# A change to a kernel

A Trainium2 kernel in Tile for eight cores. Each change is traced through the code before it is run; then its result is given, and at the end why.

## The inputs

From the reference program:

~~~python
D_MODEL = 1024
BATCH = 1
SEQ = 256
DEPTH = 1
D_PLE = 256
D_ATTN = D_MODEL // 2
HEAD_DIM = 64
N_ATTN_HEADS = D_ATTN // HEAD_DIM
D_POOL = D_MODEL - D_ATTN
POOL_WINDOWS = (2, 4, 8, 16)
N_POOL_GROUPS = len(POOL_WINDOWS)
POOL_GROUP_DIM = D_POOL // N_POOL_GROUPS
D_MIX = D_ATTN + D_POOL
D_IN_PROJ = 3 * D_ATTN + D_POOL
MOBA_BLOCK = 256
MOBA_TOPK = 3
Q_CHUNK = 64
REL_BUCKETS = 32
REL_MAX_DIST = 128
N_EXPERT_GROUPS = 4
EXPERTS_PER_GROUP = 8
D_EXPERT = 512
TOP_K_INNER = 2
RMS_EPS = 1e-6
kernel_name = "hymba_moba_pool_hiermoe_block"
_drawn_inputs = setup_float32
def setup_float32(seed: int = 0) -> dict:
    key = jax.random.key(0)
    ks = jax.random.split(key, 24)
    f32 = jnp.float32
    nrm = lambda k, shape, s: jax.random.normal(k, shape, f32) * s
    L, G, E = DEPTH, N_EXPERT_GROUPS, EXPERTS_PER_GROUP
    return {
        "x": nrm(ks[0], (BATCH, SEQ, D_MODEL), 1.0),
        "p": nrm(ks[1], (DEPTH, BATCH, SEQ, D_PLE), 1.0),
        "g_mix": 1.0 + nrm(ks[2], (L, D_MODEL), 0.05),
        "w_in": nrm(ks[3], (L, D_MODEL, D_IN_PROJ), D_MODEL ** -0.5),
        "w_pool": nrm(ks[4], (L, N_POOL_GROUPS, POOL_GROUP_DIM, POOL_GROUP_DIM), POOL_GROUP_DIM ** -0.5),
        "pool_scale": 1.0 + nrm(ks[5], (L, D_POOL), 0.1),
        "w_out": nrm(ks[6], (L, D_MIX, D_MODEL), D_MIX ** -0.5),
        "rel_bias": nrm(ks[7], (REL_BUCKETS, N_ATTN_HEADS), 0.5),
        "g_ffn": 1.0 + nrm(ks[8], (L, D_MODEL), 0.05),
        "w_r1": nrm(ks[9], (L, D_MODEL, G), D_MODEL ** -0.5),
        "b_r1": nrm(ks[10], (L, G), 0.01),
        "w_r2": nrm(ks[11], (L, G, D_MODEL, E), D_MODEL ** -0.5),
        "b_r2": nrm(ks[12], (L, G, E), 0.01),
        "w_gate": nrm(ks[13], (L, G, E, D_MODEL, D_EXPERT), D_MODEL ** -0.5),
        "w_up": nrm(ks[14], (L, G, E, D_MODEL, D_EXPERT), D_MODEL ** -0.5),
        "w_down": nrm(ks[15], (L, G, E, D_EXPERT, D_MODEL), D_EXPERT ** -0.5),
        "g_ple": 1.0 + nrm(ks[16], (L, D_MODEL), 0.05),
        "w_ple_proj": nrm(ks[17], (L, D_PLE, D_MODEL), D_PLE ** -0.5),
        "w_ple_gate": nrm(ks[18], (L, D_MODEL, D_MODEL), D_MODEL ** -0.5),
        "g_final": 1.0 + nrm(ks[19], (D_MODEL,), 0.05),
    }
def setup_float32(seed=0):
    import zlib
    import numpy as np
    out = dict(_drawn_inputs(seed))
    spreads = {}
    factors = {'b_r1': 8.0, 'b_r2': 3.13, 'g_ple': 7.163}
    for name, (base, spread) in spreads.items():
        noise = np.random.default_rng([zlib.crc32(name.encode()), seed]).standard_normal(out[name].shape)
        drawn = base * np.exp(spread * noise) if base else spread * noise
        out[name] = __import__('jax').numpy.asarray(drawn.astype(out[name].dtype))
    for name, factor in factors.items():
        out[name] = (out[name] * factor).astype(out[name].dtype)
    return out
def setup_inputs():
    return {k: jnp.asarray(v).astype(jnp.bfloat16) for k, v in setup_float32(0).items()}
~~~

## The kernel

This version passes the check below. Parts that the changes do not touch are left out, as marked.

~~~python
from contextlib import ExitStack
import numpy as np
import ml_dtypes
import concourse.bass as bass
import concourse.tile as tile
from concourse import mybir
BF = mybir.dt.bfloat16
F32 = mybir.dt.float32
ALU = mybir.AluOpType
ACT = mybir.ActivationFunctionType
AX = mybir.AxisListType
GROUPS = [list(range(8))]
ALL = ("core_a", "core_b", "hbm")
EPS = 1e-6
NEG = -1e30
CAP = 64
DEPTH = 6
def input_shard_spec():
    return {
        "w_ple_proj": (None, None, ALL),
        "w_pool": (None, ("core_a", "core_b"), "hbm", None),
        "pool_scale": (None, ("core_a", "core_b")),
        "rel_bias": (None, ALL),
        "w_gate": (None, None, ALL, None, None),
        "w_up": (None, None, ALL, None, None),
        "w_down": (None, None, ALL, None, None),
    }
def _rel_bucket(n):
    n = np.maximum(n, 0)
    nf = np.maximum(n, 1).astype(np.float32)
    large = 16 + (np.log(nf / np.float32(16)) / np.float32(np.log(8.0)) * 16).astype(np.int32)
    return np.where(n < 16, n, np.minimum(large, 31))
def _tables():
    bf = ml_dtypes.bfloat16
    oh = np.zeros((33, 512), np.float32)
    dist = 255 - np.arange(512)
    bk = _rel_bucket(dist)
    for n in range(512):
        oh[bk[n] if dist[n] >= 0 else 32, n] = 1.0
    band = np.zeros((4, 128, 2, 256), np.float32)
    pos = lambda tok: (tok % 2) * 128 + tok // 2
    for g, w in enumerate((2, 4, 8, 16)):
        for to in range(256):
            lo = max(to + 1 - w, 0)
            for ti in range(lo, to + 1):
                band[g, ti // 2, ti % 2, pos(to)] += 1.0 / (to + 1 - lo)
            band[g, to // 2, to % 2, pos(to)] -= 1.0
    p = np.arange(128)
    cb = np.zeros((128, 256), np.float32)
    for b in range(2):
        for a in range(16):
            cb[a::16, 32 * b + 2 * a + b] = 1.0
    cb[:, 64:128] = np.arange(64) - 256
    cb[:, 128:256] = (p[:, None] % 32 == p[None, :] % 32) / 1024.0
    return oh.astype(bf), band.reshape(512, 512).astype(bf), cb.astype(bf)
def kernel(tc, ins, outs):
    nc = tc.nc
    oh_np, band_np, cb_np = _tables()
    oh_d = nc.inline_tensor(oh_np, name="c_onehot")
    band_d = nc.inline_tensor(band_np, name="c_band")
    cb_d = nc.inline_tensor(cb_np, name="c_bf")
    x_d, out_d = ins["x"], outs[0]
    ET = mybir.EngineType
    ET_ALL = [ET.PE, ET.Activation, ET.DVE, ET.SP, ET.Pool]
    with (
        tc.sbuf_pool(name="sb", bufs=1) as sb,
        tc.psum_pool(name="ps", bufs=7) as pp,
# ... lines 68 to 70 left out
    ):
        def T(shape, dt=BF, name=None, tag=None):
            return sb.tile(shape, dt, name=name, tag=tag or name)
        def PS(name, dt=F32):
            n = 512 if dt == F32 else 1024
            return pp.tile([128, n], dt, name=name, tag="ps")
        R1 = T([128, 2, 1024], name="R1")
        H2 = T([128, 2, 1024], name="H2")
        G = T([128, 2, 4], F32, name="G")
        R3s = [T([128, 2, 256], name=f"R3{q}") for q in range(4)]
        OA = T([128, 8, 256], name="OA")
        PR = T([16, 2, 8, 128], name="PR")
        cc = es.enter_context(tc.collective(replica_groups=GROUPS, shared_outs=[t[:] for t in (R1, H2, G, *R3s, OA, PR)], sems=13))
        sem_r1, sem_h2, sem_g, sem_r3, sem_oa, sem_pr = cc.sems[0:2], cc.sems[2], cc.sems[3], cc.sems[4:8], cc.sems[8:12], cc.sems[12]
        mm, act, dve, gp = nc.tensor.matmul, nc.scalar, nc.vector, nc.gpsimd
        ones = T([128, 128], name="ones")
        dve.memset(ones[:], 1.0)
        ident = T([128, 128], name="ident")
        gp.affine_select(ident[:], ones[:], pattern=[[1, 128]], compare_op=ALU.is_equal, fill=0.0, base=0, channel_multiplier=-1)
        onesf = T([128, 128], F32, name="onesf")
        gp.memset(onesf[:], 1.0)
        wz = T([128, 512], name="wz")
        gp.memset(wz[:], 0.5)
        def keep_pe_clock(n):
            f_ps = PS("f_ps")
            for _ in range(n):
                mm(f_ps[:], lhsT=ones[:], rhs=wz[:], start=True, stop=True)
        keep_pe_clock(6)
        stream = []
        def ld(out, in_):
            i = nc.sync.dma_start(out=out, in_=in_)
            if len(stream) >= DEPTH:
                tc.add_manual_dep(i.ins, stream[-DEPTH].ins.name, mybir.DependencyInfo(mybir.DependencyClass.Sync, mybir.DependencyReason.DATA))
            stream.append(i)
        grow = T([8, 2, 128], name="grow")
        gp.dma_start(out=grow[:, 0, :], in_=ins["g_mix"][0].rearrange("(k p) -> k p", p=128))
        relb = T([33, 1], name="relb")
        dve.memset(relb[:], NEG)
        gp.dma_start(out=relb[0:32, :], in_=ins["rel_bias"][:, :])
        oh = T([33, 512], name="oh")
        gp.dma_start(out=oh[:], in_=oh_d[:, :])
        xs = T([128, 2, 1024], name="xs")
# ... lines 113 to 116 left out
        wi = T([128, 8, 4, 64], name="wi")
# ... lines 118 to 122 left out
        pid_s = nc.sync.partition_id()
        warm = T([1, 1], name="warm")
        act.activation(warm[:], ones[0:1, 0:1], ACT.Exp)
        band = T([128, 2, 256], name="band")
        ld(band[:].rearrange("p b t -> p (b t)"), band_d[bass.ds((pid_s // 2) * 128, 128), :])
        wo = T([128, 2, 1024], name="wo")
        wod = ins["w_out"][0]
        ld(wo[:, 1, 0:512], wod[bass.ds((pid_s // 2) * 128 + 512, 128), 0:512])
        frow = T([1, 512], name="frow")
        toe = T([128, 258], name="toe")
        wd = T([128, 4, 4, 1024], name="wd")
        pa = T([128, 2, 256], name="pa")
        wpc = T([128, 2, 128], name="wpc")
        wpg = T([128, 8, 1024], name="wpg")
        def stream_weights():
            ld(wo[:, 1, 512:1024], wod[bass.ds((pid_s // 2) * 128 + 512, 128), 512:1024])
            ld(wo[0:64, 0, :], wod[bass.ds(pid_s * 64, 64), :])
            for e in range(4):
                for w, nm in ((wg, "w_gate"), (wu, "w_up")):
                    for dt in range(8):
                        if w is wg and e == 0 and dt == 4:
                            fa = frow[:]
                            nc.sync.dma_start(out=toe[:], in_=bass.AP(fa.tensor, fa.offset, [fa.ap[0], [2, 128], [1, 258]]))
                        if w is wu and e == 0 and dt == 0:
                            ld(pa[:], ins["p"][0, 0].rearrange("(p b) d -> p b d", b=2))
                            ld(wpc[:], ins["w_ple_proj"][0].rearrange("(p k) c -> p k c", k=2))
                        ld(w[:, e, dt, :], ins[nm][0, e, 0, bass.ts(dt, 128), :])
            for q in range(4):
                for e in range(4):
                    for h in range(2):
                        ld(wd[:, e, 2 * h:2 * h + 2, bass.ts(q, 256)],
                           ins["w_down"][0, e, 0].rearrange("(f p) d -> p f d", p=128)[:, 2 * h:2 * h + 2, bass.ts(q, 256)])
            for k in range(8):
                for h in range(2):
                    ld(wpg[:, k, bass.ts(h, 512)], ins["w_ple_gate"][0, bass.ts(k, 128), bass.ts(h, 512)])
        gp.dma_start(out=grow[:, 1, :], in_=ins["g_ple"][0].rearrange("(k p) -> k p", p=128))
        cb = T([128, 256], name="cb")
        gp.dma_start(out=cb[:], in_=cb_d[:, :])
        flip = T([128, 128], name="flip")
        gp.affine_select(flip[:], ones[:], pattern=[[1, 128]], compare_op=ALU.is_equal, fill=0.0, base=-127, channel_multiplier=1)
        mhalf = T([128, 2], F32, name="mhalf")
        gp.memset(mhalf[:], -0.5)
        epst = T([128, 1], F32, name="epst")
        gp.memset(epst[:], EPS)
        def rsq(out, in_):
            return gp.tensor_tensor(out, in_, mhalf[:, 0:out.shape[-1]], ALU.pow)
        E = [cb[:, 32 * b:32 * b + 32] for b in range(2)]
        iotam = cb[:, 64:128]
        qmat = T([128, 128], F32, name="qmat")
# ... lines 172 to 174 left out
        junk = T([128, 512], name="junk")
        junk2 = T([128, 512], name="junk2")
        hT = T([128, 8, 256], name="hT")
        gcf = T([128, 16], F32, name="gcf")
# ... lines 179 to 235 left out
        gfc = T([128, 8], name="gfc")
        wrg = T([128, 8, 36], F32, name="wrg")
        rbias = T([32, 36], name="rbias")
        g4 = T([4, 2, 256], name="g4")
        sel = T([4, 128], name="sel")
        gff = T([128, 2, 256], name="gff")
        gfr, gfin = gff[:, 0, :], gff[:, 1, :]
        ltri = T([128, 128], name="ltri")
        with tc.issue_after(pow1.ins):
# ... lines 245 to 250 left out
            gp.tensor_copy(pscf[:], psc[:])
            gp.dma_start(out=rbias[:, 0:4], in_=ins["b_r1"][0:1, :].broadcast_to([32, 4]))
            gp.dma_start(out=rbias[:, 4:36], in_=ins["b_r2"][0].rearrange("(o g) e -> o (g e)", o=1).broadcast_to([32, 32]))
            gp.dma_start(out=g4[:, 0, :], in_=ins["g_ffn"][0].rearrange("(j c) -> j c", j=4))
            gp.dma_start(out=g4[:, 1, :], in_=ins["g_final"].rearrange("(j c) -> j c", j=4))
            gp.affine_select(sel[:], ones[0:4, :], pattern=[[1, 128]], compare_op=ALU.is_ge, fill=0.0, base=0, channel_multiplier=-32)
            gp.affine_select(sel[:], sel[:], pattern=[[-1, 128]], compare_op=ALU.is_ge, fill=0.0, base=31, channel_multiplier=32)
            gp.affine_select(ltri[:], ones[:], pattern=[[1, 128]], compare_op=ALU.is_gt, fill=0.0, base=0, channel_multiplier=-1)
            gp.tensor_tensor(wrg[:, :, 0:4], wr1[:], gfc[:].unsqueeze(2).broadcast_to([128, 8, 4]), ALU.mult)
            for g in range(4):
                gp.tensor_tensor(wrg[:, :, 4 + 8 * g:12 + 8 * g], wr2[:, g], gfc[:].unsqueeze(2).broadcast_to([128, 8, 8]), ALU.mult)
        toev = toe[:].rearrange("p (j two) -> p two j", two=2)
        toes = ((toev[:, 1, 0:128], toev[:, 0, 1:129]), (toev[:, 0, 0:128], toev[:, 1, 0:128]))
        s_ps = [PS("s_ps"), PS("s_ps")]
        for bq in range(2):
# ... lines 266 to 274 left out
        PT = T([128, 2, 256], name="PT")
# ... lines 276 to 305 left out
        P1 = T([128, 2, 1024], name="P1")
# ... lines 307 to 316 left out
        for h in range(2):
            n = cc.remote_dma_broadcast_einops(R1[:, :, bass.ts(h, 512)], P1[:, :, bass.ts(h, 512)], remote_sem=sem_r1[h],
                                               rearrange="R (S a) b f -> S (R a) b f", sizes={"a": 16})
            cc.wait_inc(sem_r1[h], n, acquire=[R1[:, :, bass.ts(h, 512)]])
        gp_ps = PS("gp_ps", BF)
        nc.tensor.transpose(gp_ps[:, 0:8], grow[:, 1, :], ident[0:8, 0:8])
        dve.tensor_copy(gcf[:, 8:16], gp_ps[:, 0:8])
        gf_ps = PS("gf_ps")
        mm(gf_ps[:], lhsT=sel[:], rhs=g4[:].rearrange("j a c -> j (a c)"), start=True, stop=True)
        act.copy(gff[:].rearrange("p a c -> p (a c)"), gf_ps[:])
        x1_ps = [PS("x1_ps"), PS("x1_ps")]
        x1 = T([128, 256], F32, name="x1")
        ss2 = T([128, 1], F32, name="ss2")
        x1Tr_ps = PS("x1Tr_ps")
# ... lines 331 to 344 left out
        ssq = PS("ssq")
        mm(ssq[:, 0:1], lhsT=qmat[:], rhs=ss2[:], start=True, stop=True)
        for k in range(8):
            mm(lg_ps[0:32, 0:36], lhsT=x1Tr[:, k, :], rhs=wrg[:, k, :], start=k == 0, stop=k == 7)
        x1T_ps = PS("x1T_ps")
        for dt in range(8):
            for b in range(2):
                mm(x1T_ps[:, bass.ts(dt, 32)], lhsT=R1[:, b, bass.ts(dt, 128)], rhs=E[b], start=b == 0, stop=b == 1)
        pT_ps = PS("pT_ps", BF)
        pav = pa[:].rearrange("p b (d k) -> p b k d", k=2)
        for b in range(2):
            for k in range(2):
                nc.tensor.transpose(pT_ps[:, bass.ts(2 * b + k, 128)], pav[:, b, k, :], ident[:])
        pT = T([128, 4, 128], name="pT")
        act.copy(pT[:].rearrange("p a t -> p (a t)"), pT_ps[:, 0:512])
        keep_pe_clock(5)
        x1g2 = T([128, 256], F32, name="x1g2")
        gp.tensor_tensor(x1g2[:], x1[:], gff[:, 0, :], ALU.mult)
        t2 = T([128, 1], F32, name="t2")
        dve.tensor_scalar(t2[:], ssq[:, 0:1], EPS, None, ALU.add)
        rs2 = T([128, 1], F32, name="rs2")
        rsq(rs2[:], t2[:])
        x1b = T([128, 256], name="x1b")
        gp.tensor_scalar(x1b[:], x1g2[:], rs2[:], None, ALU.mult)
        for j in range(4):
            n = cc.remote_dma_broadcast_einops(H2[:, :, bass.ts(j, 256)], x1b[32 * j:32 * j + 32, :], remote_sem=sem_h2,
                                               repeat="R (a b) f -> S (R a) b f", sizes={"a": 16, "b": 2})
        cc.wait_inc(sem_h2, 4 * n, acquire=[H2[:]])
        lg = T([32, 36], F32, name="lg")
        dve.scalar_tensor_tensor(lg[:], lg_ps[0:32, 0:36], rs2[0:32, :], rbias[:], ALU.mult, ALU.add)
        nm1 = T([32, 1], F32, name="nm1")
        dve.tensor_reduce(nm1[:], lg[:, 0:4], AX.X, ALU.max, negate=True)
        e1 = T([32, 4], F32, name="e1")
        s1 = T([32, 1], F32, name="s1")
        act.activation(e1[:], lg[:, 0:4], ACT.Exp, bias=nm1[:], accum_out=s1[:])
        pj_ps = PS("pj_ps")
        PJ = T([128, 2, 128], name="PJ")
        for b in range(2):
            for k in range(2):
                mm(pj_ps[:, bass.ts(b, 128)], lhsT=pT[:, 2 * b + k, :], rhs=wpc[:, k, :], start=k == 0, stop=k == 1)
        keep_pe_clock(6)
        ng = T([32, 4], F32, name="ng")
        dve.tensor_scalar(ng[:], lg[:, 0:4], nm1[:], 0.0, ALU.add, ALU.is_lt)
        lm = T([32, 4, 8], F32, name="lm")
        dve.scalar_tensor_tensor(lm[:], ng[:].unsqueeze(2).broadcast_to([32, 4, 8]), NEG, lg[:, 4:36].rearrange("t (g e) -> t g e", g=4), ALU.mult, ALU.add)
# ... lines 390 to 403 left out
        gt = T([32, 8, 4], F32, name="gt")
        dve.tensor_scalar(gt[:].rearrange("t e g -> t g e"), exm[:].rearrange("t (g e) -> t g e", g=4), rd2[:], r1[:], ALU.mult, ALU.mult)
        n = cc.remote_dma_broadcast_einops(G[:], gt[:], remote_sem=sem_g, rearrange="R (a b) S g -> S (R a) b g", sizes={"a": 16, "b": 2})
        cc.wait_inc(sem_g, n, acquire=[G[:]])
        act.mul(PJ[:].rearrange("p b c -> p (b c)"), pj_ps[:, 0:256], 0.5)
        n = cc.remote_dma_broadcast_einops(PR[:], PJ[:], remote_sem=sem_pr, rearrange="R (S a) b f -> S a b R f", sizes={"a": 16})
        cc.wait_inc(sem_pr, n, acquire=[PR[:]])
        x1g = T([128, 8, 32], F32, name="x1g")
        dve.tensor_tensor(x1g[:], x1T_ps[:, 0:256].rearrange("p (k t) -> p k t", k=8), gcf[:, 8:16].unsqueeze(2).broadcast_to([128, 8, 32]), ALU.mult)
        mk = T([128, 2, 4], name="mk")
        dve.tensor_scalar(mk[:], G[:], 0.0, None, ALU.is_gt)
        pos_ps = PS("pos_ps")
        mkf = mk[:].rearrange("p b e -> p (b e)")
# ... lines 417 to 425 left out
        OH = T([128, 8, CAP], name="OH")
        dve.tensor_tensor(OH[:], iotam.unsqueeze(1).broadcast_to([128, 8, CAP]), posm[:].unsqueeze(2).broadcast_to([128, 8, CAP]), ALU.is_equal)
        Pg = T([128, 8, CAP], name="Pg")
        pg_i = gp.tensor_tensor(Pg[:], OH[:], gh[:].rearrange("p b e -> p (b e)").unsqueeze(2).broadcast_to([128, 8, CAP]), ALU.mult)
        xtra = T([128, 2, 1024], name="xtra", tag="P1")
        with tc.issue_after(pg_i.ins):
            gp.memset(xtra[:], 0.0)
        hd = T([128, 8, 256], name="hd")
        cmax = T([128, 1], F32, name="cmax")
        cnt = T([128, 1], mybir.dt.int32, name="cnt")
        dve.tensor_reduce(cmax[:], pos_ps[:, 8:12], AX.X, ALU.max)
        dve.tensor_copy(cnt[:], cmax[:])
        def dispatch(hd, OH):
            OHb = OH[:].rearrange("p (b e) s -> p b (e s)", b=2)
            for st in range(2):
                for k in range(2):
                    d_ps = PS("d_ps")
                    for i in range(4):
                        for b in range(2):
                            mm(d_ps[:, bass.ts(i, 128)], lhsT=H2[:, b, bass.ts(4 * k + i, 128)], rhs=OHb[:, b, bass.ts(st, 128)], start=b == 0, stop=b == 1)
                    eng = act.copy if k == 0 else dve.tensor_copy
                    eng(hd[:, 4 * k:4 * k + 4, bass.ts(st, 128)], d_ps[:].rearrange("p (i s) -> p i s", i=4))
        def expert(e, hd, hid):
            gu = []
            for w in (wg, wu):
                ps_ = PS("gu_ps")
                gu.append(ps_)
                for dt in range(8):
                    for ft in range(4):
                        mm(ps_[:, 64 * ft:64 * ft + 64], lhsT=w[:, e, dt, bass.ts(ft, 128)], rhs=hd[:, dt, bass.ts(e, 64)],
                           start=dt == 0 and ft == 0, stop=dt == 7 and ft == 3)
            th = T([128, 256], F32, name=f"th{e % 2}")
            act.activation(th[:], gu[0][:, 0:256], ACT.Tanh, scale=0.5)
            tg = T([128, 256], F32, name=f"tg{e % 2}")
            dve.scalar_tensor_tensor(tg[:], th[:], 1.0, gu[0][:, 0:256], ALU.add, ALU.mult)
            dve.tensor_tensor(hid[:, e].rearrange("p f s -> p (f s)"), tg[:], gu[1][:, 0:256], ALU.mult)
        def combine_matrix(C, Pg):
            c_ps = PS("c_ps", BF)
            for st in range(2):
                for b in range(2):
                    nc.tensor.transpose(c_ps[:, 256 * st + 128 * b:256 * st + 128 * b + 128],
                                        Pg[:, 4 * b + 2 * st:4 * b + 2 * st + 2, :].rearrange("p e s -> p (e s)"), ident[:])
            act.copy(C[:].rearrange("p s t -> p (s t)"), c_ps[:, 0:512])
        def down(q, hid, ysb):
            y2_ps = PS("y2_ps")
            for st in range(2):
                for ft in range(4):
                    for ei in range(2):
                        e = 2 * st + ei
                        mm(y2_ps[64 * ei:64 * ei + 64, bass.ts(st, 256)], lhsT=hid[:, e, ft, :],
                           rhs=wd[:, e, ft, bass.ts(q, 256)], start=ft == 0, stop=ft == 3)
            act.copy(ysb.rearrange("p s c -> p (s c)"), y2_ps[:])
        def to_tokens(C, ysb):
            m_ps = PS("m_ps")
            for b in range(2):
                for st in range(2):
                    mm(m_ps[:, bass.ts(b, 256)], lhsT=C[:, st, bass.ts(b, 128)], rhs=ysb[:, st, :], start=st == 0, stop=st == 1)
            return m_ps
        dispatch(hd, OH)
        hid = T([128, 4, 4, CAP], name="hid")
        C = T([128, 2, 256], name="C")
        pj = T([128, 256], name="pj")
        for e in range(4):
            expert(e, hd, hid)
            if e == 0:
                combine_matrix(C, Pg)
        x2 = T([128, 256], F32, name="x2")
        ss3 = T([128, 1], F32, name="ss3")
        x2gT = T([128, 8, 32], name="x2gT")
        def post(q):
            R3 = R3s[q]
            sl = slice(32 * q, 32 * q + 32)
            x2_ps = PS("x2_ps")
            for b in range(2):
                mm(x2_ps[sl, 0:256], lhsT=E[b], rhs=R3[:, b, :], start=b == 0, stop=b == 1)
            x2T_ps = PS("x2T_ps")
            for i in range(2):
                for b in range(2):
                    mm(x2T_ps[:, bass.ts(i, 32)], lhsT=R3[:, b, bass.ts(i, 128)], rhs=E[b], start=b == 0, stop=b == 1)
            dve.tensor_tensor(x2[sl, :], x2_ps[sl, 0:256], x1[sl, :], ALU.add)
            act.activation(junk[sl, 0:256], x2[sl, :], ACT.Square, accum_out=ss3[sl, :])
            for i in range(2):
                dt = 2 * q + i
                dve.scalar_tensor_tensor(x2gT[:, dt, :], x2T_ps[:, bass.ts(i, 32)], gcf[:, 8 + dt:9 + dt], x1g[:, dt, :], ALU.mult, ALU.add)
        gl_ps = pp2.tile([128, 512], F32, name="gl_ps", tag="gl")
        def gl(dt):
            for j in range(4):
                mm(gl_ps[32 * j:32 * j + 32, 0:256], lhsT=x2gT[:, dt, :], rhs=wpg[:, dt, bass.ts(j, 256)], start=dt == 0, stop=dt == 7)
        ysb = T([128, 4, 2, 256], name="ysb", tag="wi")
        P3s = T([128, 4, 2, 256], name="P3s", tag="xs")
        def y2(q):
            down(q, hid, ysb[:, q])
            return ysb[:, q]
        def combine(q, ysb):
            m_ps = to_tokens(C, ysb)
            P3 = P3s[:, q]
            dve.tensor_tensor(P3, m_ps[:].rearrange("p (b c) -> p b c", b=2), xtra[:, :, bass.ts(q, 256)], ALU.add)
            n = cc.remote_dma_broadcast_einops(R3s[q][:], P3, remote_sem=sem_r3[q], rearrange="R (S a) b f -> S (R a) b f", sizes={"a": 16})
            cc.wait_inc(sem_r3[q], n, acquire=[R3s[q][:]])
        ys = [y2(0), y2(1)]
        big = nc.values_load(cnt[0:1, 0:1], engines=ET_ALL, min_val=0, max_val=256)
        npass = 256 // CAP - 1
        with tc.If(big > CAP):
# ... lines 529 to 534 left out
            with tc.For_i(0, npass, 1) as r, tc.For_i(0, 4, 1) as e:
# ... lines 536 to 562 left out
                for h in range(2):
                    for b in range(2):
                        m_ps = PS("m_ps")
                        mm(m_ps[:], lhsT=Cx[:, bass.ts(b, 128)], rhs=ysx[:, bass.ts(h, 512)], start=True, stop=True)
                        dve.tensor_tensor(xtra[:, b, bass.ts(h, 512)], m_ps[:], xtra[:, b, bass.ts(h, 512)], ALU.add)
        combine(0, ys[0])
        ys.append(y2(2))
        combine(1, ys[1])
        post(0)
        pj_ps = PS("pj_ps")
        for j in range(4):
            for b in range(2):
                mm(pj_ps[32 * j:32 * j + 32, 0:256], lhsT=E[b][0:16, :], rhs=PR[:, b, 2 * j:2 * j + 2, :].rearrange("a r f -> a (r f)"), start=b == 0, stop=b == 1)
        ys.append(y2(3))
        act.copy(pj[:], pj_ps[:, 0:256])
        combine(2, ys[2])
        post(1)
        combine(3, ys[3])
        post(2)
        for dt in range(3):
            gl(dt)
        post(3)
        for dt in range(3, 6):
            gl(dt)
        sp = PS("sp")
        mm(sp[:, 0:1], lhsT=qmat[:], rhs=ss3[:], start=True, stop=True)
        t3 = T([128, 1], F32, name="t3")
        dve.tensor_scalar(t3[:], sp[:, 0:1], EPS, 4.0, ALU.add, ALU.mult)
        rs3 = T([128, 1], F32, name="rs3")
        rsq(rs3[:], t3[:])
        for dt in range(6, 8):
            gl(dt)
        x2p = T([128, 256], name="x2p")
        dve.tensor_tensor(x2p[:], x2[:], pj[:], ALU.add)
        th3 = T([128, 256], name="th3")
        act.activation(th3[:], gl_ps[:, 0:256], ACT.Tanh, scale=rs3[:])
        g3 = T([128, 256], name="g3")
        dve.tensor_tensor(g3[:], th3[:], pj[:], ALU.mult)
        x3 = T([128, 256], name="x3")
        dve.tensor_tensor(x3[:], g3[:], x2p[:], ALU.add)
        ss4 = T([128, 1], F32, name="ss4")
        dve.scalar_tensor_tensor(junk2[:, 0:256], x3[:], 1.0, x3[:], ALU.mult, ALU.mult, accum_out=ss4[:])
        x3g = T([128, 256], name="x3g")
        dve.tensor_tensor(x3g[:], x3[:], gfin, ALU.mult)
        sqw = T([1, 1], name="sqw")
        act.activation(sqw[:], th3[0:1, 0:1], ACT.Sqrt, scale=0.0, bias=1.0)
        sp4 = PS("sp4")
        mm(sp4[:, 0:1], lhsT=qmat[:], rhs=ss4[:], start=True, stop=True)
        rt4 = T([128, 1], F32, name="rt4")
        act.activation(rt4[:], sp4[:, 0:1], ACT.Sqrt, bias=epst[:])
        rs4 = T([128, 1], F32, name="rs4")
        dve.reciprocal(rs4[:], rt4[:])
        ob = T([128, 256], name="ob")
        dve.tensor_scalar(ob[:], x3g[:], rs4[:], None, ALU.mult)
        for j in range(4):
            n = cc.remote_dma_broadcast_einops(OA[32 * j:32 * j + 32], ob[32 * j:32 * j + 32, :], remote_sem=sem_oa[j], repeat="R p f -> S p R f")
            cc.wait_inc(sem_oa[j], n, acquire=[OA[32 * j:32 * j + 32]])
        for j in range(4):
            eng = nc.sync if j % 2 == 0 else nc.scalar
            eng.dma_start(out=out_d[0].rearrange("(r t) d -> t r d", t=32)[:, :, bass.ts(j, 256)], in_=OA[32 * j:32 * j + 32, :, :])
~~~

## The check

Each version is built for the chip and then run in the instruction-level simulator with its race detector on. The run must end, and the outputs must be finite and agree with the reference within bounds. A version can fail by a data race, a semaphore race, a deadlock, NaN or inf, wrong values, a read of memory that it has not written, or a refusal by the build. The simulator fills memory that was never written with NaN and refuses most reads of bytes that still belong to an earlier tile. Tile gives a tile its slot at its first write; tiles of one tag take their slots in the order in which the code first writes them, while other ready work may be reordered; a deadlock over slots is found when the kernel is built.

## Change 1, to the kernel above

~~~diff
--- before.py
+++ after.py
@@ -17,7 +17,10 @@
 DEPTH = 6
 def input_shard_spec():
     return {
-        "w_ple_proj": (None, None, ALL),
+        "p": (None, None, ("core_a", "core_b"), None),
+        "w_ple_proj": (None, None, "hbm"),
+        "w_ple_gate": (None, None, "hbm"),
+        "g_final": ("hbm",),
         "w_pool": (None, ("core_a", "core_b"), "hbm", None),
         "pool_scale": (None, ("core_a", "core_b")),
         "rel_bias": (None, ALL),
@@ -52,12 +55,17 @@
             cb[a::16, 32 * b + 2 * a + b] = 1.0
     cb[:, 64:128] = np.arange(64) - 256
     cb[:, 128:256] = (p[:, None] % 32 == p[None, :] % 32) / 1024.0
-    return oh.astype(bf), band.reshape(512, 512).astype(bf), cb.astype(bf)
+    own = np.zeros((8, 128, 258), np.float32)
+    for r in range(8):
+        own[r, p, 128 * (p % 2) + 16 * r + p % 32 // 2] = 1.0
+        own[r, :, 256 + r % 2] = 1.0
+    return oh.astype(bf), band.reshape(512, 512).astype(bf), cb.astype(bf), own.reshape(1024, 258).astype(bf)
 def kernel(tc, ins, outs):
     nc = tc.nc
-    oh_np, band_np, cb_np = _tables()
+    oh_np, band_np, cb_np, own_np = _tables()
     oh_d = nc.inline_tensor(oh_np, name="c_onehot")
     band_d = nc.inline_tensor(band_np, name="c_band")
+    own_d = nc.inline_tensor(own_np, name="c_own")
     cb_d = nc.inline_tensor(cb_np, name="c_bf")
     x_d, out_d = ins["x"], outs[0]
     ET = mybir.EngineType
@@ -77,11 +85,11 @@
         R1 = T([128, 2, 1024], name="R1")
         H2 = T([128, 2, 1024], name="H2")
         G = T([128, 2, 4], F32, name="G")
-        R3s = [T([128, 2, 256], name=f"R3{q}") for q in range(4)]
+        R3s = [T([128, 4, 256], name=f"R3{q}") for q in range(4)]
         OA = T([128, 8, 256], name="OA")
-        PR = T([16, 2, 8, 128], name="PR")
-        cc = es.enter_context(tc.collective(replica_groups=GROUPS, shared_outs=[t[:] for t in (R1, H2, G, *R3s, OA, PR)], sems=13))
-        sem_r1, sem_h2, sem_g, sem_r3, sem_oa, sem_pr = cc.sems[0:2], cc.sems[2], cc.sems[3], cc.sems[4:8], cc.sems[8:12], cc.sems[12]
+        SSA = T([128, 8], F32, name="SSA")
+        cc = es.enter_context(tc.collective(replica_groups=GROUPS, shared_outs=[t[:] for t in (R1, H2, G, *R3s, OA, SSA)], sems=13))
+        sem_r1, sem_h2, sem_g, sem_r3, sem_oa, sem_ss = cc.sems[0:2], cc.sems[2], cc.sems[3], cc.sems[4:8], cc.sems[8:12], cc.sems[12]
         mm, act, dve, gp = nc.tensor.matmul, nc.scalar, nc.vector, nc.gpsimd
         ones = T([128, 128], name="ones")
         dve.memset(ones[:], 1.0)
@@ -131,9 +139,10 @@
         frow = T([1, 512], name="frow")
         toe = T([128, 258], name="toe")
         wd = T([128, 4, 4, 1024], name="wd")
-        pa = T([128, 2, 256], name="pa")
-        wpc = T([128, 2, 128], name="wpc")
-        wpg = T([128, 8, 1024], name="wpg")
+        pa = T([64, 256], name="pa")
+        wpp = T([128, 2, 512], name="wpp")
+        wpg = T([128, 8, 512], name="wpg")
+        own = T([128, 258], name="own")
         def stream_weights():
             ld(wo[:, 1, 512:1024], wod[bass.ds((pid_s // 2) * 128 + 512, 128), 512:1024])
             ld(wo[0:64, 0, :], wod[bass.ds(pid_s * 64, 64), :])
@@ -144,8 +153,7 @@
                             fa = frow[:]
                             nc.sync.dma_start(out=toe[:], in_=bass.AP(fa.tensor, fa.offset, [fa.ap[0], [2, 128], [1, 258]]))
                         if w is wu and e == 0 and dt == 0:
-                            ld(pa[:], ins["p"][0, 0].rearrange("(p b) d -> p b d", b=2))
-                            ld(wpc[:], ins["w_ple_proj"][0].rearrange("(p k) c -> p k c", k=2))
+                            ld(own[:], own_d[bass.ds(pid_s * 128, 128), :])
                         ld(w[:, e, dt, :], ins[nm][0, e, 0, bass.ts(dt, 128), :])
             for q in range(4):
                 for e in range(4):
@@ -153,8 +161,11 @@
                         ld(wd[:, e, 2 * h:2 * h + 2, bass.ts(q, 256)],
                            ins["w_down"][0, e, 0].rearrange("(f p) d -> p f d", p=128)[:, 2 * h:2 * h + 2, bass.ts(q, 256)])
             for k in range(8):
-                for h in range(2):
-                    ld(wpg[:, k, bass.ts(h, 512)], ins["w_ple_gate"][0, bass.ts(k, 128), bass.ts(h, 512)])
+                if k == 2:
+                    ld(pa[:], ins["p"][0, 0])
+                    for kk in range(2):
+                        ld(wpp[:, kk, :], ins["w_ple_proj"][0, bass.ts(kk, 128), :])
+                ld(wpg[:, k, :], ins["w_ple_gate"][0, bass.ts(k, 128), :])
         gp.dma_start(out=grow[:, 1, :], in_=ins["g_ple"][0].rearrange("(k p) -> k p", p=128))
         cb = T([128, 256], name="cb")
         gp.dma_start(out=cb[:], in_=cb_d[:, :])
@@ -236,7 +247,10 @@
         gfc = T([128, 8], name="gfc")
         wrg = T([128, 8, 36], F32, name="wrg")
         rbias = T([32, 36], name="rbias")
-        g4 = T([4, 2, 256], name="g4")
+        g4 = T([4, 256], name="g4")
+        g2 = T([2, 256], name="g2")
+        sel2 = T([2, 128], name="sel2")
+        qmat2 = T([128, 128], F32, name="qmat2")
         sel = T([4, 128], name="sel")
         gff = T([128, 2, 256], name="gff")
         gfr, gfin = gff[:, 0, :], gff[:, 1, :]
@@ -251,14 +265,19 @@
             gp.tensor_copy(pscf[:], psc[:])
             gp.dma_start(out=rbias[:, 0:4], in_=ins["b_r1"][0:1, :].broadcast_to([32, 4]))
             gp.dma_start(out=rbias[:, 4:36], in_=ins["b_r2"][0].rearrange("(o g) e -> o (g e)", o=1).broadcast_to([32, 32]))
-            gp.dma_start(out=g4[:, 0, :], in_=ins["g_ffn"][0].rearrange("(j c) -> j c", j=4))
-            gp.dma_start(out=g4[:, 1, :], in_=ins["g_final"].rearrange("(j c) -> j c", j=4))
+            gp.dma_start(out=g4[:], in_=ins["g_ffn"][0].rearrange("(j c) -> j c", j=4))
+            gp.dma_start(out=g2[:], in_=ins["g_final"].rearrange("(j c) -> j c", j=2))
             gp.affine_select(sel[:], ones[0:4, :], pattern=[[1, 128]], compare_op=ALU.is_ge, fill=0.0, base=0, channel_multiplier=-32)
             gp.affine_select(sel[:], sel[:], pattern=[[-1, 128]], compare_op=ALU.is_ge, fill=0.0, base=31, channel_multiplier=32)
+            gp.affine_select(sel2[:], ones[0:2, :], pattern=[[1, 128]], compare_op=ALU.is_ge, fill=0.0, base=0, channel_multiplier=-64)
+            gp.affine_select(sel2[:], sel2[:], pattern=[[-1, 128]], compare_op=ALU.is_ge, fill=0.0, base=63, channel_multiplier=64)
             gp.affine_select(ltri[:], ones[:], pattern=[[1, 128]], compare_op=ALU.is_gt, fill=0.0, base=0, channel_multiplier=-1)
             gp.tensor_tensor(wrg[:, :, 0:4], wr1[:], gfc[:].unsqueeze(2).broadcast_to([128, 8, 4]), ALU.mult)
             for g in range(4):
                 gp.tensor_tensor(wrg[:, :, 4 + 8 * g:12 + 8 * g], wr2[:, g], gfc[:].unsqueeze(2).broadcast_to([128, 8, 8]), ALU.mult)
+            gp.memset(qmat2[:], 0.0)
+            for off in (0, 64, -64):
+                gp.affine_select(qmat2[:], qmat2[:], pattern=[[1, 128]], compare_op=ALU.not_equal, fill=1.0 / 1024, base=off, channel_multiplier=-1)
         toev = toe[:].rearrange("p (j two) -> p two j", two=2)
         toes = ((toev[:, 1, 0:128], toev[:, 0, 1:129]), (toev[:, 0, 0:128], toev[:, 1, 0:128]))
         s_ps = [PS("s_ps"), PS("s_ps")]
@@ -322,7 +341,8 @@
         nc.tensor.transpose(gp_ps[:, 0:8], grow[:, 1, :], ident[0:8, 0:8])
         dve.tensor_copy(gcf[:, 8:16], gp_ps[:, 0:8])
         gf_ps = PS("gf_ps")
-        mm(gf_ps[:], lhsT=sel[:], rhs=g4[:].rearrange("j a c -> j (a c)"), start=True, stop=True)
+        mm(gf_ps[:, 0:256], lhsT=sel[:], rhs=g4[:], start=True, stop=True)
+        mm(gf_ps[:, 256:512], lhsT=sel2[:], rhs=g2[:], start=True, stop=True)
         act.copy(gff[:].rearrange("p a c -> p (a c)"), gf_ps[:])
         x1_ps = [PS("x1_ps"), PS("x1_ps")]
         x1 = T([128, 256], F32, name="x1")
@@ -346,18 +366,9 @@
         mm(ssq[:, 0:1], lhsT=qmat[:], rhs=ss2[:], start=True, stop=True)
         for k in range(8):
             mm(lg_ps[0:32, 0:36], lhsT=x1Tr[:, k, :], rhs=wrg[:, k, :], start=k == 0, stop=k == 7)
-        x1T_ps = PS("x1T_ps")
-        for dt in range(8):
-            for b in range(2):
-                mm(x1T_ps[:, bass.ts(dt, 32)], lhsT=R1[:, b, bass.ts(dt, 128)], rhs=E[b], start=b == 0, stop=b == 1)
-        pT_ps = PS("pT_ps", BF)
-        pav = pa[:].rearrange("p b (d k) -> p b k d", k=2)
-        for b in range(2):
-            for k in range(2):
-                nc.tensor.transpose(pT_ps[:, bass.ts(2 * b + k, 128)], pav[:, b, k, :], ident[:])
-        pT = T([128, 4, 128], name="pT")
-        act.copy(pT[:].rearrange("p a t -> p (a t)"), pT_ps[:, 0:512])
         keep_pe_clock(5)
+        x1h = T([128, 256], name="x1h")
+        act.copy(x1h[:], x1[:])
         x1g2 = T([128, 256], F32, name="x1g2")
         gp.tensor_tensor(x1g2[:], x1[:], gff[:, 0, :], ALU.mult)
         t2 = T([128, 1], F32, name="t2")
@@ -377,11 +388,15 @@
         e1 = T([32, 4], F32, name="e1")
         s1 = T([32, 1], F32, name="s1")
         act.activation(e1[:], lg[:, 0:4], ACT.Exp, bias=nm1[:], accum_out=s1[:])
-        pj_ps = PS("pj_ps")
-        PJ = T([128, 2, 128], name="PJ")
+        bases = []
+        base = T([128, 2, 1024], name="base", tag="P1")
         for b in range(2):
-            for k in range(2):
-                mm(pj_ps[:, bass.ts(b, 128)], lhsT=pT[:, 2 * b + k, :], rhs=wpc[:, k, :], start=k == 0, stop=k == 1)
+            for h in range(2):
+                b_ps = PS("b_ps")
+                for j in range(2):
+                    rows = slice(64 * h + 32 * j, 64 * h + 32 * j + 32)
+                    mm(b_ps[:, bass.ts(j, 256)], lhsT=own[rows, bass.ts(b, 128)], rhs=x1h[rows, :], start=True, stop=True)
+                bases.append((b, h, b_ps))
         keep_pe_clock(6)
         ng = T([32, 4], F32, name="ng")
         dve.tensor_scalar(ng[:], lg[:, 0:4], nm1[:], 0.0, ALU.add, ALU.is_lt)
@@ -405,11 +420,8 @@
         dve.tensor_scalar(gt[:].rearrange("t e g -> t g e"), exm[:].rearrange("t (g e) -> t g e", g=4), rd2[:], r1[:], ALU.mult, ALU.mult)
         n = cc.remote_dma_broadcast_einops(G[:], gt[:], remote_sem=sem_g, rearrange="R (a b) S g -> S (R a) b g", sizes={"a": 16, "b": 2})
         cc.wait_inc(sem_g, n, acquire=[G[:]])
-        act.mul(PJ[:].rearrange("p b c -> p (b c)"), pj_ps[:, 0:256], 0.5)
-        n = cc.remote_dma_broadcast_einops(PR[:], PJ[:], remote_sem=sem_pr, rearrange="R (S a) b f -> S a b R f", sizes={"a": 16})
-        cc.wait_inc(sem_pr, n, acquire=[PR[:]])
-        x1g = T([128, 8, 32], F32, name="x1g")
-        dve.tensor_tensor(x1g[:], x1T_ps[:, 0:256].rearrange("p (k t) -> p k t", k=8), gcf[:, 8:16].unsqueeze(2).broadcast_to([128, 8, 32]), ALU.mult)
+        for b, h, b_ps in bases:
+            act.copy(base[:, b, bass.ts(h, 512)], b_ps[:])
         mk = T([128, 2, 4], name="mk")
         dve.tensor_scalar(mk[:], G[:], 0.0, None, ALU.is_gt)
         pos_ps = PS("pos_ps")
@@ -427,9 +439,6 @@
         dve.tensor_tensor(OH[:], iotam.unsqueeze(1).broadcast_to([128, 8, CAP]), posm[:].unsqueeze(2).broadcast_to([128, 8, CAP]), ALU.is_equal)
         Pg = T([128, 8, CAP], name="Pg")
         pg_i = gp.tensor_tensor(Pg[:], OH[:], gh[:].rearrange("p b e -> p (b e)").unsqueeze(2).broadcast_to([128, 8, CAP]), ALU.mult)
-        xtra = T([128, 2, 1024], name="xtra", tag="P1")
-        with tc.issue_after(pg_i.ins):
-            gp.memset(xtra[:], 0.0)
         hd = T([128, 8, 256], name="hd")
         cmax = T([128, 1], F32, name="cmax")
         cnt = T([128, 1], mybir.dt.int32, name="cnt")
@@ -465,7 +474,11 @@
                 for b in range(2):
                     nc.tensor.transpose(c_ps[:, 256 * st + 128 * b:256 * st + 128 * b + 128],
                                         Pg[:, 4 * b + 2 * st:4 * b + 2 * st + 2, :].rearrange("p e s -> p (e s)"), ident[:])
-            act.copy(C[:].rearrange("p s t -> p (s t)"), c_ps[:, 0:512])
+            for B0 in range(2):
+                for B1 in range(2):
+                    for st in range(2):
+                        eng = act.copy if st == 0 else dve.tensor_copy
+                        eng(C[:, st, 2 * B1 + B0, :].rearrange("p (g c a) -> p g c a", g=4, c=2), spread(c_ps[:, 256 * st + 128 * B0:256 * st + 128 * B0 + 128], B1))
         def down(q, hid, ysb):
             y2_ps = PS("y2_ps")
             for st in range(2):
@@ -475,51 +488,58 @@
                         mm(y2_ps[64 * ei:64 * ei + 64, bass.ts(st, 256)], lhsT=hid[:, e, ft, :],
                            rhs=wd[:, e, ft, bass.ts(q, 256)], start=ft == 0, stop=ft == 3)
             act.copy(ysb.rearrange("p s c -> p (s c)"), y2_ps[:])
-        def to_tokens(C, ysb):
-            m_ps = PS("m_ps")
-            for b in range(2):
-                for st in range(2):
-                    mm(m_ps[:, bass.ts(b, 256)], lhsT=C[:, st, bass.ts(b, 128)], rhs=ysb[:, st, :], start=st == 0, stop=st == 1)
-            return m_ps
+        def spread(t, B1):
+            return t.rearrange("p (g c a) -> p g c a", g=4, c=2)[:, :, B1, :].unsqueeze(2).broadcast_to([t.shape[0], 4, 2, 16])
+        idd = T([128, 2, 128], name="idd")
+        for B1 in range(2):
+            dve.tensor_copy(idd[:, B1, :].rearrange("p (g c a) -> p g c a", g=4, c=2), spread(ident[:], B1))
         dispatch(hd, OH)
         hid = T([128, 4, 4, CAP], name="hid")
-        C = T([128, 2, 256], name="C")
+        C = T([128, 2, 4, 128], name="C")
+        parity = T([128, 2], F32, name="parity")
+        gp.tensor_copy(parity[:], own[:, 256:258])
         pj = T([128, 256], name="pj")
         for e in range(4):
             expert(e, hd, hid)
             if e == 0:
                 combine_matrix(C, Pg)
-        x2 = T([128, 256], F32, name="x2")
-        ss3 = T([128, 1], F32, name="ss3")
-        x2gT = T([128, 8, 32], name="x2gT")
+        x2a = pp2.tile([128, 512], F32, name="x2a", tag="x2a")
+        ss3 = T([128, 2], F32, name="ss3")
+        x2gT = T([128, 8, 64], name="x2gT")
         def post(q):
             R3 = R3s[q]
-            sl = slice(32 * q, 32 * q + 32)
-            x2_ps = PS("x2_ps")
-            for b in range(2):
-                mm(x2_ps[sl, 0:256], lhsT=E[b], rhs=R3[:, b, :], start=b == 0, stop=b == 1)
+            h, j = q // 2, q % 2
             x2T_ps = PS("x2T_ps")
             for i in range(2):
-                for b in range(2):
-                    mm(x2T_ps[:, bass.ts(i, 32)], lhsT=R3[:, b, bass.ts(i, 128)], rhs=E[b], start=b == 0, stop=b == 1)
-            dve.tensor_tensor(x2[sl, :], x2_ps[sl, 0:256], x1[sl, :], ALU.add)
-            act.activation(junk[sl, 0:256], x2[sl, :], ACT.Square, accum_out=ss3[sl, :])
+                for B in range(4):
+                    mm(x2T_ps[:, 64 * i + 32 * (B // 2):64 * i + 32 * (B // 2) + 32], lhsT=R3[:, B, bass.ts(i, 128)], rhs=E[B % 2], start=B % 2 == 0, stop=B % 2 == 1)
+            for B in range(4):
+                sl = slice(64 * j + 32 * (B // 2), 64 * j + 32 * (B // 2) + 32)
+                mm(x2a[sl, bass.ts(h, 256)], lhsT=E[B % 2], rhs=R3[:, B, :], start=B % 2 == 0, stop=B % 2 == 1)
             for i in range(2):
                 dt = 2 * q + i
-                dve.scalar_tensor_tensor(x2gT[:, dt, :], x2T_ps[:, bass.ts(i, 32)], gcf[:, 8 + dt:9 + dt], x1g[:, dt, :], ALU.mult, ALU.add)
-        gl_ps = pp2.tile([128, 512], F32, name="gl_ps", tag="gl")
+                dve.tensor_scalar(x2gT[:, dt, :], x2T_ps[:, bass.ts(i, 64)], gcf[:, 8 + dt:9 + dt], None, ALU.mult)
+            sl = slice(64 * j, 64 * j + 64)
+            act.activation(junk[sl, 0:256], x2a[sl, bass.ts(h, 256)], ACT.Square, accum_out=ss3[sl, h:h + 1])
         def gl(dt):
-            for j in range(4):
-                mm(gl_ps[32 * j:32 * j + 32, 0:256], lhsT=x2gT[:, dt, :], rhs=wpg[:, dt, bass.ts(j, 256)], start=dt == 0, stop=dt == 7)
+            for j in range(2):
+                mm(gl_ps[64 * j:64 * j + 64, 0:256], lhsT=x2gT[:, dt, :], rhs=wpg[:, dt, bass.ts(j, 256)], start=dt == 0, stop=dt == 7)
         ysb = T([128, 4, 2, 256], name="ysb", tag="wi")
-        P3s = T([128, 4, 2, 256], name="P3s", tag="xs")
+        P3s = [T([128, 2, 4, 256], name="P3a", tag="xs"), T([128, 2, 4, 256], name="P3b", tag="hT")]
         def y2(q):
             down(q, hid, ysb[:, q])
             return ysb[:, q]
         def combine(q, ysb):
-            m_ps = to_tokens(C, ysb)
-            P3 = P3s[:, q]
-            dve.tensor_tensor(P3, m_ps[:].rearrange("p (b c) -> p b c", b=2), xtra[:, :, bass.ts(q, 256)], ALU.add)
+            P3 = P3s[q // 2][:, q % 2]
+            for B1 in range(2):
+                m_ps = PS("m_ps")
+                for B0 in range(2):
+                    mm(m_ps[:, bass.ts(B0, 256)], lhsT=idd[:, B1, :], rhs=base[:, B0, bass.ts(q, 256)], start=B0 == 0, stop=False)
+                for B0 in range(2):
+                    for st in range(2):
+                        mm(m_ps[:, bass.ts(B0, 256)], lhsT=C[:, st, 2 * B1 + B0, :], rhs=ysb[:, st, :], start=False, stop=st == 1)
+                eng = dve.tensor_copy if B1 == 0 else act.copy
+                eng(P3[:, 2 * B1:2 * B1 + 2, :].rearrange("p b c -> p (b c)"), m_ps[:])
             n = cc.remote_dma_broadcast_einops(R3s[q][:], P3, remote_sem=sem_r3[q], rearrange="R (S a) b f -> S (R a) b f", sizes={"a": 16})
             cc.wait_inc(sem_r3[q], n, acquire=[R3s[q][:]])
         ys = [y2(0), y2(1)]
@@ -564,38 +584,49 @@
                     for b in range(2):
                         m_ps = PS("m_ps")
                         mm(m_ps[:], lhsT=Cx[:, bass.ts(b, 128)], rhs=ysx[:, bass.ts(h, 512)], start=True, stop=True)
-                        dve.tensor_tensor(xtra[:, b, bass.ts(h, 512)], m_ps[:], xtra[:, b, bass.ts(h, 512)], ALU.add)
+                        dve.tensor_tensor(base[:, b, bass.ts(h, 512)], m_ps[:], base[:, b, bass.ts(h, 512)], ALU.add)
         combine(0, ys[0])
         ys.append(y2(2))
         combine(1, ys[1])
         post(0)
+        ys.append(y2(3))
+        combine(2, ys[2])
+        combine(3, ys[3])
+        post(1)
+        gl_ps = PS("gl_ps")
+        pT_ps = PS("pT_ps", BF)
+        for k in range(2):
+            nc.tensor.transpose(pT_ps[:, bass.ts(k, 64)], pa[:, bass.ts(k, 128)], ident[0:64, 0:64])
+        pT = T([128, 2, 64], name="pT")
+        dve.tensor_copy(pT[:].rearrange("p k t -> p (k t)"), pT_ps[:, 0:128])
+        for dt in range(4):
+            gl(dt)
+        post(2)
         pj_ps = PS("pj_ps")
-        for j in range(4):
-            for b in range(2):
-                mm(pj_ps[32 * j:32 * j + 32, 0:256], lhsT=E[b][0:16, :], rhs=PR[:, b, 2 * j:2 * j + 2, :].rearrange("a r f -> a (r f)"), start=b == 0, stop=b == 1)
-        ys.append(y2(3))
-        act.copy(pj[:], pj_ps[:, 0:256])
-        combine(2, ys[2])
-        post(1)
-        combine(3, ys[3])
-        post(2)
-        for dt in range(3):
-            gl(dt)
+        for j in range(2):
+            for k in range(2):
+                mm(pj_ps[64 * j:64 * j + 64, 0:256], lhsT=pT[:, k, :], rhs=wpp[:, k, bass.ts(j, 256)], start=k == 0, stop=k == 1)
+        act.mul(pj[:], pj_ps[:, 0:256], 0.5)
+        gl(4)
+        gl(5)
         post(3)
-        for dt in range(3, 6):
-            gl(dt)
         sp = PS("sp")
-        mm(sp[:, 0:1], lhsT=qmat[:], rhs=ss3[:], start=True, stop=True)
+        for h in range(2):
+            mm(sp[:, 0:1], lhsT=qmat2[:], rhs=ss3[:, h:h + 1], start=h == 0, stop=h == 1)
         t3 = T([128, 1], F32, name="t3")
         dve.tensor_scalar(t3[:], sp[:, 0:1], EPS, 4.0, ALU.add, ALU.mult)
         rs3 = T([128, 1], F32, name="rs3")
         rsq(rs3[:], t3[:])
-        for dt in range(6, 8):
-            gl(dt)
+        gl(6)
+        gl(7)
+        x2p0 = T([128, 256], F32, name="x2p0")
+        dve.scalar_tensor_tensor(x2p0[:], x2a[:, 0:256], parity[:, 0:1], pj[:], ALU.mult, ALU.add)
         x2p = T([128, 256], name="x2p")
-        dve.tensor_tensor(x2p[:], x2[:], pj[:], ALU.add)
+        dve.scalar_tensor_tensor(x2p[:], x2a[:, 256:512], parity[:, 1:2], x2p0[:], ALU.mult, ALU.add)
         th3 = T([128, 256], name="th3")
         act.activation(th3[:], gl_ps[:, 0:256], ACT.Tanh, scale=rs3[:])
+        sqw = T([1, 1], name="sqw")
+        act.activation(sqw[:], th3[0:1, 0:1], ACT.Sqrt, scale=0.0, bias=1.0)
         g3 = T([128, 256], name="g3")
         dve.tensor_tensor(g3[:], th3[:], pj[:], ALU.mult)
         x3 = T([128, 256], name="x3")
@@ -604,19 +635,27 @@
         dve.scalar_tensor_tensor(junk2[:, 0:256], x3[:], 1.0, x3[:], ALU.mult, ALU.mult, accum_out=ss4[:])
         x3g = T([128, 256], name="x3g")
         dve.tensor_tensor(x3g[:], x3[:], gfin, ALU.mult)
-        sqw = T([1, 1], name="sqw")
-        act.activation(sqw[:], th3[0:1, 0:1], ACT.Sqrt, scale=0.0, bias=1.0)
+        n = cc.remote_dma_broadcast_einops(SSA[:], ss4[:], remote_sem=sem_ss, repeat="R p c -> S p (R c)")
+        cc.wait_inc(sem_ss, n, acquire=[SSA[:]])
+        for j in range(4):
+            n = cc.remote_dma_broadcast_einops(OA[32 * j:32 * j + 32], x3g[32 * j:32 * j + 32, :], remote_sem=sem_oa[j], repeat="R p f -> S p R f")
+            cc.wait_inc(sem_oa[j], n, acquire=[OA[32 * j:32 * j + 32]])
         sp4 = PS("sp4")
-        mm(sp4[:, 0:1], lhsT=qmat[:], rhs=ss4[:], start=True, stop=True)
-        rt4 = T([128, 1], F32, name="rt4")
-        act.activation(rt4[:], sp4[:, 0:1], ACT.Sqrt, bias=epst[:])
-        rs4 = T([128, 1], F32, name="rs4")
+        SSv = SSA[:].rearrange("p (g h) -> p h g", h=2)
+        for h in range(2):
+            mm(sp4[:, 0:4], lhsT=qmat2[:], rhs=SSv[:, h, :], start=h == 0, stop=h == 1)
+        rt4 = T([128, 4], F32, name="rt4")
+        act.activation(rt4[:], sp4[:, 0:4], ACT.Sqrt, bias=epst[:])
+        rs4 = T([128, 4], F32, name="rs4")
         dve.reciprocal(rs4[:], rt4[:])
-        ob = T([128, 256], name="ob")
-        dve.tensor_scalar(ob[:], x3g[:], rs4[:], None, ALU.mult)
-        for j in range(4):
-            n = cc.remote_dma_broadcast_einops(OA[32 * j:32 * j + 32], ob[32 * j:32 * j + 32, :], remote_sem=sem_oa[j], repeat="R p f -> S p R f")
-            cc.wait_inc(sem_oa[j], n, acquire=[OA[32 * j:32 * j + 32]])
-        for j in range(4):
-            eng = nc.sync if j % 2 == 0 else nc.scalar
-            eng.dma_start(out=out_d[0].rearrange("(r t) d -> t r d", t=32)[:, :, bass.ts(j, 256)], in_=OA[32 * j:32 * j + 32, :, :])
+        FO = T([128, 8, 256], name="FO", tag="wi")
+        outv = out_d[0].rearrange("(g t) (h j c) -> j t g h c", g=4, h=2, j=2)
+        for j in range(2):
+            js = slice(64 * j, 64 * j + 64)
+            for r in (0, 2, 4, 6, 7):
+                dve.tensor_scalar(FO[js, r, :], OA[js, r, :], rs4[js, r // 2:r // 2 + 1], None, ALU.mult)
+            for r in (1, 3, 5):
+                act.activation(FO[js, r, :], OA[js, r, :], ACT.Copy, scale=rs4[js, r // 2:r // 2 + 1])
+            for h in range(2):
+                eng = nc.sync if h == 0 else nc.scalar
+                eng.dma_start(out=outv[j, :, :, h], in_=FO[js].rearrange("t (g h) c -> t h g c", h=2)[:, h])
~~~

### Trace

1. Hunks in order.
- Shard spec: `p` goes over core_a/core_b; `w_ple_proj`, `w_ple_gate` and `g_final` over hbm.
- New table `own`, [1024, 258].
- R3s grow to [128,4,256]; PR is replaced by SSA; the 13th semaphore becomes `sem_ss`.
- `pa`, `wpp`, `wpg` change shape and loads.
- `g4` splits into `g4`/`g2`; `sel2` and `qmat2` are new.
- `x1T_ps`, `pT` and `PJ` leave their old places; `x1h` arrives.
- Four `b_ps` tiles (tag ps) feed `base` (tag P1), which replaces xtra.
- `C` becomes [128,2,4,128]; `idd` and `parity` are new.
- `x2a` takes a pp2 tile; `gl_ps` moves to tag ps; P3s goes to tags xs and hT.
- The tail scales after the gather, with `FO` on tag wi.

2. Sharding. `own[r, :, 256 + r % 2] = 1.0` treats hbm as r%2. `band_d[bass.ds((pid_s // 2) * 128, 128), :]` beside w_pool's (core_a, core_b) shard makes those axes pid//2. `p` is then 64 tokens per core pair and fits `pa` [64,256]. `w_ple_proj` is 256x512, filled by two 128-row loads into `wpp`. `w_ple_gate` is 1024x512, eight row loads into `wpg`. `g_final` is 512, reshaped to [2,256] for `g2`. All agree.

3. Collective. PR's send and wait are both removed, and `sem_ss` takes cc.sems[12]; one `wait_inc` follows the SSA broadcast. SSA is [128,8] F32 and its source `ss4` is [128,1]. No waiter on `sem_pr` remains.

4. Selections. `qmat2` is zeroed, then passes with off 0, 64 and -64 fill 1/1024 where off - p + m = 0, so m = p - off. Row p sums p and p±64. `sel2` picks j = m//64 and matches x2a's layout, 64 partitions per 256 columns. The two matmuls into `gf_ps` use K=4 and K=2, both starting at partition 0. The second `start=True` clears bits but leaves the first half's data, and nothing accumulates afterwards.

5. `base`, by hand. `own` row p has its one at 128*(p%2)+16r+(p%32)//2. x1 row 32*quarter+t is the core's token t in that quarter of the columns. The loop is:
`rows = slice(64 * h + 32 * j, 64 * h + 32 * j + 32)`
`mm(b_ps[:, bass.ts(j, 256)], lhsT=own[rows, bass.ts(b, 128)], rhs=x1h[rows, :], start=True, stop=True)`
Quarter 2h+j lands in columns 512h+256j. The values are right: other tokens get zero, and each core contributes only its own tokens.

6. Does anything order the two matmuls of one `b_ps`? First trip, b=0 h=0: j=0 reads partitions 0-31 (row tile 0) into columns 0-255 of a bank; j=1 reads 32-63 (row tile 32) into columns 256-511 of that same bank. Each outputs 128 partitions, so all four quadrants are shared. At b=0 h=1 the row tiles are 64 and 96; the last trip, b=1 h=1, is again 64 and 96. A PS tile is 512 fp32, exactly 2 KiB, hence one bank. The Trainium skill's tensor engine page says matmuls on distinct row groups run concurrently, about 4 ns apart; in-order start and end do not separate their writes. Its PSUM page says different row tiles may not access one bank at the same time, that software must synchronise them, and that disjoint columns collide as well. Tile gives two TensorE instructions queue order only, and its stated exception is this very case. There is no semaphore and no second tile between j=0 and j=1. The conflict stands on all four tiles.

7. Is a comparable pair closed elsewhere? `x2a[sl, ...]` uses E[B%2] over all 128 rows and varies only the column tile, which may share a bank. `gl` uses K=128 with output at 0 and 64. The `pT_ps` transposes both read 64 partitions from 0. `pj_ps` is K=128. Only `b_ps` mixes row tiles.

8. PSUM slots. Four `b_ps` stay live from their matmuls to `act.copy(base[...], b_ps[:])`, with f_ps and then pos_ps among seven slots. The lines between (390-403) are left out. In the tail, `gl_ps` holds one slot while post, pj_ps and sp turn over. No printed line shows a cycle. pp2's definition is left out; it has one tag before and one tag after.

9. Accumulation in `combine`. The first matmul, B0=0, has start=True and clears the bank's bits in all quadrants; B0=1 with start=False overwrites columns 256-511, whose bits are clear. By those bits, the C products then add to both halves. `x2a` for h=1 clears bits over quadrants whose h=0 groups are already finished, so data stays. `gl_ps` at j=0 and j=1 lies in different quadrants, so each dt=0 start is independent.

10. Token order. P3 partition 32g+16c+a carries group 2g+B1, so cores 2g and 2g+1 both receive 64 tokens. R3[16R+a, 2*B1+B0] summed by E[B0] gives local row 32*B1+2a+B0, as `sl` expects. `parity` selects the core's column half, and 0.5*pj*(1+tanh) is the gated term. `outv` puts token 64g+t and column 512h+256j+c from OA[64j+t, 2g+h]. The indexing is sound.

11. Space and reuse. P3a, P3b, FO and base are each 4096 bytes per partition, as xs, hT, wi and P1 are. `wpg` falls 8 KiB and, with PR and the other tiles that shrink or leave counted too, the additions are smaller. `spread` is defined before `combine_matrix` runs. `parity` reads `own` after the stream load writes it. DVE's x2p reads a single PSUM tensor, its scalar and `x2p0` coming from SBUF. No illegal operand appears.

12. Weighing. The arithmetic, shapes and semaphores hold. What this trace finds is the adjacent `b_ps` pair from row tiles 64h and 64h+32 into one bank, which no line orders; it arises on every core and does not depend on routing. The slot question over lines 390-403 is only possible. The forecast is a PSUM bank conflict at the first `b_ps`, with the residual doubt being whether the check flags that pair.

Verdict before the run: it fails with a data race (chance of passing: 24 in 100).

### Result

The version failed with a data race.

~~~text
concourse.bass_interp.WorkerRaceCondition: Worker process crashed during simulation: 1 (exit code 1), 2 (exit code 1), 3 (exit code 1), 4 (exit code 1), 5 (exit code 1), 6 (exit code 1), 7 (exit code 1), 8 (exit code 1)
Worker 1 raised bass_rust.PsumBankConflict: PSUM bank conflict (core 0): PE WRITE(b_ps_590) and the earlier PE WRITE(b_ps_590) both use PSUM bank 2, partitions 0-31, and nothing orders them: the earlier instruction is PE instruction #235 and engine PE is only synchronized with PE instructions through #214. PSUM collision: two Tensor Engine matmuls from different row tiles (stationary operands at SBUF partitions 0 and 32, tiling mode 32x128) write the same PSUM bank quadrant (partitions 0-127 and 0-127) without ordering. The PE array runs different row tiles of one tiling mode concurrently; on  [cut]
Prior Instruction I-591 :  PE Matmult wait:S[Activation_88]>=21 out=[dt.float32@b_ps_590_set:[[512, 128], [1, 256]]] in=[dt.bfloat16@x1h_567_set:[[256, 32], [1, 256]], dt.bfloat16@own_167_set:[[258, 32], [1, 128]]] start_tensor_calc=True stop_tensor_calc=True tile_size=(32, 128) tile_position=(0, 0) ldweights=False  layer=timed_kernel
Current Instruction I-592 :  PE Matmult out=[dt.float32@b_ps_590_set+256:[[512, 128], [1, 256]]] in=[dt.bfloat16@x1h_567_set+8192:[[256, 32], [1, 256]], dt.bfloat16@own_167_set+8256:[[258, 32], [1, 128]]] start_tensor_calc=True stop_tensor_calc=True tile_size=(32, 128) tile_position=(32, 0) ldweights=False  update:S[PE_88]+=7 layer=timed_kernel
Prior Instruction Traceback:
File "kernel.py", line 398, in kernel
mm(b_ps[:, bass.ts(j, 256)], lhsT=own[rows, bass.ts(b, 128)], rhs=x1h[rows, :], start=True, stop=True)
~~~

## Why change 1 failed

Another version passed the same check. Against the failing version:

~~~diff
--- before.py
+++ after.py
@@ -390,13 +390,12 @@
         act.activation(e1[:], lg[:, 0:4], ACT.Exp, bias=nm1[:], accum_out=s1[:])
         bases = []
         base = T([128, 2, 1024], name="base", tag="P1")
-        for b in range(2):
-            for h in range(2):
-                b_ps = PS("b_ps")
-                for j in range(2):
-                    rows = slice(64 * h + 32 * j, 64 * h + 32 * j + 32)
-                    mm(b_ps[:, bass.ts(j, 256)], lhsT=own[rows, bass.ts(b, 128)], rhs=x1h[rows, :], start=True, stop=True)
-                bases.append((b, h, b_ps))
+        for j in range(4):
+            b_ps = PS("b_ps")
+            rows = slice(32 * j, 32 * j + 32)
+            for b in range(2):
+                mm(b_ps[:, bass.ts(b, 256)], lhsT=own[rows, bass.ts(b, 128)], rhs=x1h[rows, :], start=True, stop=True)
+            bases.append(b_ps)
         keep_pe_clock(6)
         ng = T([32, 4], F32, name="ng")
         dve.tensor_scalar(ng[:], lg[:, 0:4], nm1[:], 0.0, ALU.add, ALU.is_lt)
@@ -420,8 +419,8 @@
         dve.tensor_scalar(gt[:].rearrange("t e g -> t g e"), exm[:].rearrange("t (g e) -> t g e", g=4), rd2[:], r1[:], ALU.mult, ALU.mult)
         n = cc.remote_dma_broadcast_einops(G[:], gt[:], remote_sem=sem_g, rearrange="R (a b) S g -> S (R a) b g", sizes={"a": 16, "b": 2})
         cc.wait_inc(sem_g, n, acquire=[G[:]])
-        for b, h, b_ps in bases:
-            act.copy(base[:, b, bass.ts(h, 512)], b_ps[:])
+        for j, b_ps in enumerate(bases):
+            act.copy(base[:, :, bass.ts(j, 256)], b_ps[:].rearrange("p (b c) -> p b c", b=2))
         mk = T([128, 2, 4], name="mk")
         dve.tensor_scalar(mk[:], G[:], 0.0, None, ALU.is_gt)
         pos_ps = PS("pos_ps")
@@ -537,7 +536,7 @@
                     mm(m_ps[:, bass.ts(B0, 256)], lhsT=idd[:, B1, :], rhs=base[:, B0, bass.ts(q, 256)], start=B0 == 0, stop=False)
                 for B0 in range(2):
                     for st in range(2):
-                        mm(m_ps[:, bass.ts(B0, 256)], lhsT=C[:, st, 2 * B1 + B0, :], rhs=ysb[:, st, :], start=False, stop=st == 1)
+                        mm(m_ps[:, bass.ts(B0, 256)], lhsT=C[:, st, 2 * B1 + B0, :], rhs=ysb[:, st, :], start=False, stop=B0 == 1 and st == 1)
                 eng = dve.tensor_copy if B1 == 0 else act.copy
                 eng(P3[:, 2 * B1:2 * B1 + 2, :].rearrange("p b c -> p (b c)"), m_ps[:])
             n = cc.remote_dma_broadcast_einops(R3s[q][:], P3, remote_sem=sem_r3[q], rearrange="R (S a) b f -> S (R a) b f", sizes={"a": 16})
~~~

The inner loop `for j in range(2):` sends two matmuls into one `b_ps`. For b=0, h=0 the operands are `own[0:32]`/`x1h[0:32]` and then `own[32:64]`/`x1h[32:64]`, so the stationary operand starts at SBUF partition 0 and then 32. These are row tiles (0, 0) and (32, 0) in tiling mode 32x128. Both write 128 partitions of bank 2, columns 0-255 and 256-511. Disjoint columns do not help, because the unit is the bank quadrant. I-591 and I-592 are consecutive on PE, and the message says PE is synchronized with PE only through #214 while the earlier write is #235. Queue order does not separate row tiles, which the array runs concurrently.

The rule is printed in the message and in the Trainium skill's PSUM page: different row tiles may not access one bank at the same time, and software must order them.

Hunk 1 gives each row tile its own `b_ps` and lets `b` choose the column half, so both writers of a bank share one row tile. Hunk 2 changes the evacuation to match. This cures the conflict. Hunk 3 changes only a `stop` flag in `combine`, whose matmuls all read 128 partitions; it does not touch the `b_ps` pair, and no run printed here shows its effect alone.

A chip is expected to report an error here as well. The PSUM page reports that two TensorE writes from different row tiles of one tiling mode into one bank and quadrant raise error 1004 at four or more columns per matmul; here there are 256. This pair on a chip: not run.

The trace in hindsight. The forecast was right. Step 6 decided it: row tiles 0 and 32, one bank, all four quadrants, no ordering line between, the very pair the message names. Step 4 noted that both `gf_ps` matmuls start at partition 0; they therefore share a row tile, although step 7 does not list that pair. Step 9's reading of the accumulation bits follows the PSUM page. Step 8 left slots over unseen lines 390-403 as only possible; the other version passes with four `b_ps` tiles still held, so that doubt is settled for that version. Step 12's remaining doubt, whether the check flags the pair, is settled by the message.

To carry over. When small-K matmuls slice their operands at different 32-partition starts, check that no two of those row tiles of one tiling mode write the same PSUM bank and quadrant without an ordering wait or an explicit drain, even at disjoint columns; issue order on TensorE does not separate them.
